# A change to a kernel

A Trainium2 kernel in Tile. Each change is traced through the code before it is run; then its result is given, and at the end why.

## The inputs

From the reference program:

~~~python
D_MODEL = 1024
BATCH = 1
SEQ = 2048
DEPTH = 1
CHUNK = 64
N_LEFT_CHUNKS = 8
BAND = (N_LEFT_CHUNKS + 1) * CHUNK
A_HEADS = 8
A_HEAD_DIM = 64
A_WIDTH = A_HEADS * A_HEAD_DIM
REL_CLIP = 256
B_HEADS = 8
B_HEAD_DIM = 64
B_WIDTH = B_HEADS * B_HEAD_DIM
IDX_HEADS = 8
IDX_DIM = 32
TOPK_MAX = 256
Q_BLOCK = 128
ROPE_THETA = 500000.0
ROT_DIM_B = B_HEAD_DIM // 4
ROT_DIM_IDX = IDX_DIM // 4
EPS = 1e-6
NEG = -1e30
SPLIT_SIZES = (
    A_WIDTH, A_WIDTH, A_WIDTH, A_WIDTH,
    B_WIDTH, B_HEAD_DIM, B_HEAD_DIM, B_WIDTH,
    IDX_HEADS * IDX_DIM, IDX_DIM, IDX_HEADS,
    D_MODEL, D_MODEL,
)
IN_WIDTH = sum(SPLIT_SIZES)
kernel_name = "hybrid_chunked_relpos_dsa_gated_block"
_drawn_inputs = setup_inputs
def setup_inputs(seed: int = 0) -> dict:
    key = jax.random.key(seed)
    ks = jax.random.split(key, 10)
    nrm = jax.random.normal
    return {
        "x": nrm(ks[0], (BATCH, SEQ, D_MODEL), jnp.float32),
        "norm_gain": 1.0 + 0.05 * nrm(ks[1], (DEPTH, D_MODEL), jnp.float32),
        "w_in": nrm(ks[2], (DEPTH, D_MODEL, IN_WIDTH), jnp.float32) * D_MODEL ** -0.5,
        "b_merge": 0.05 * nrm(ks[3], (DEPTH, 2, D_MODEL), jnp.float32),
        "rel_bias": 0.2 * nrm(ks[4], (DEPTH, A_HEADS, 2 * REL_CLIP + 1), jnp.float32),
        "w_branch_a": nrm(ks[5], (DEPTH, A_WIDTH, D_MODEL), jnp.float32) * A_WIDTH ** -0.5,
        "w_branch_b": nrm(ks[6], (DEPTH, B_WIDTH, D_MODEL), jnp.float32) * B_WIDTH ** -0.5,
        "w_out": nrm(ks[7], (DEPTH, D_MODEL, D_MODEL), jnp.float32) * D_MODEL ** -0.5,
        "final_norm_gain": 1.0 + 0.05 * nrm(ks[8], (D_MODEL,), jnp.float32),
    }
def setup_inputs(seed=0):
    import zlib
    import numpy as np
    out = dict(_drawn_inputs(seed))
    spreads = {}
    factors = {'norm_gain': 5.638, 'b_merge': 8.0, 'rel_bias': 8.0}
    for name, (base, spread) in spreads.items():
        noise = np.random.default_rng([zlib.crc32(name.encode()), seed]).standard_normal(out[name].shape)
        drawn = base * np.exp(spread * noise) if base else spread * noise
        out[name] = __import__('jax').numpy.asarray(drawn.astype(out[name].dtype))
    for name, factor in factors.items():
        out[name] = (out[name] * factor).astype(out[name].dtype)
    return out
~~~

## The kernel

This version passes the check below. Parts that the changes do not touch are left out, as marked.

~~~python
from contextlib import ExitStack
import concourse.bass as bass
import concourse.tile as tile
from concourse import mybir
from concourse._compat import with_exitstack
from concourse.masks import make_identity
F32 = mybir.dt.float32
F32R = mybir.dt.float32r
BF16 = mybir.dt.bfloat16
I32 = mybir.dt.int32
I16 = mybir.dt.int16
U16 = mybir.dt.uint16
I8 = mybir.dt.int8
AF = mybir.ActivationFunctionType
OP = mybir.AluOpType
PSUM = bass.MemoryType.PSUM
DRAM = bass.MemoryType.DRAM
S = 2048
D = 1024
KT = D // 128
NT = S // 128
NG = S // 512
H = 8
HD = 64
TOPK = 256
WT = 288
EPS = 1e-6
FAR = 1e30
LGC = 1.0
YB = {"a": 1, "b": 1}
EVERY, MODE = 3, 1
PFB = 1
EARLY = 400
KVO = 6
ROUNDS = 2
OPEN = 142
SGB, TYB = 1, 1
ACC3 = 99
BLOCKS = [2, 4, 5, 6, 7, 8, 9, 10, 11, 12, 13, 14, 15, 3]
PUMP = 4300
SQD = (2,)
FIRST = (2, 4)
SB, HB = 2, 3
WK, WAT = 5, 1
SPL, LEAD = 96, 8
CA_, CB_, TAILB = 26, 9, 260
NEWTON, HALVES = 3, 2
GATE, OFF = 1, 60.0
BI0 = 10
PH, AOF, ASP, BSP = 2, 1, 2, 4
WE = False
QUADS = "qb zb zb qb zb zb ka za za za za ka gb gb qa ga ga qa"
QB, CTB, WSB = 1, 2, 5
W2AT = (2, 0)
TPE, LOE = "gpsimd", "vector"
FMAX = 3.4028234663852886e38
OUT = -2e38
SLOTS = [2048, 1696, 1792, 1920]
PASSES = 8
FADE = 0.8
WIDE = 0.8
SEL0, TOL = 252.0, 4.0
UNITS = [(n, c) for n, k in (("zb", 4), ("za", 4), ("gb", 2), ("ga", 2), ("qb", 2), ("va", 2), ("ka", 2), ("qa", 2))
         for c in range(k)]
def quantile(p):
    from statistics import NormalDist
    return NormalDist().inv_cdf(p)
def tail(z):
    from statistics import NormalDist
    return 1.0 - NormalDist().cdf(z)
def f32(ap):
    return ap.bitcast(F32)
def pieces(n):
    w = [512] * (n // 512) + ([n % 512] if n % 512 else [])
    if len(w) > 1 and w[-1] < 256:
        w[-2:] = [w[-2] + w[-1] - 256, 256]
    return [(sum(w[:i]), w[i]) for i in range(len(w))]
@with_exitstack
def block_kernel(ctx: ExitStack, tc: tile.TileContext, io, dbg=None):
    nc = tc.nc
    x, out = io["x"], io["out"]
    def pool(name, **kw):
        if kw.get("space") != DRAM:
            kw["reuse_waits"] = "tile"
        return tc.tile_pool(name=name, bufs=kw.pop("bufs", 1), **kw)
    consts = ctx.enter_context(pool("consts"))
    dram = ctx.enter_context(pool("dram", space=DRAM))
    def scratch(name, shape, dt=F32):
        if dbg is not None and name in dbg:
            return nc.dram_tensor("dbg_" + name, shape, dt, kind="ExternalOutput").ap()
        return dram.tile(shape, dt, name=name)
# ... lines 92 to 103 left out
    sAD = [scratch(f"sAD{g}", [D, 512]) for g in range(NG)]
    sBD = [scratch(f"sBD{g}", [D, 512]) for g in range(NG)]
    biasD = [scratch(f"biasD{h}", [128, 640]) for h in range(H)]
    tD = scratch("tD", [NG, 128, KT, 512])
    mD = scratch("mD", [NG, 128, KT, 512])
    qD = [scratch(f"qD{u}", [3, 128, 512]) for u in range(len(UNITS))]
    ident = consts.tile([128, 128], F32, name="ident")
    make_identity(nc, ident)
    def rsqrt(pool_, v, tag, n=1):
        y = pool_.tile([128, n], I32, name=tag + "y", tag=tag + "y")
        a = pool_.tile([128, n], F32, name=tag + "a", tag=tag + "a")
# ... lines 115 to 127 left out
    xpool = phase_p.enter_context(pool("xT"))
    ev = phase_p.enter_context(pool("ev", bufs=2))
    a_st = phase_p.enter_context(ExitStack())
    apool = a_st.enter_context(pool("xA"))
    parts = {(s, h, z): (apool if s + h == 2 else xpool).tile([128, 4, 512], F32R, name=f"x{z}{s}{h}")
             for s in range(2) for h in range(2) for z in "hl"}
    class Rows:
        def __init__(self, s, z):
            self.halves = [parts[s, h, z] for h in range(2)]
        def __getitem__(self, i):
            return self.halves[i[1] // 4][(i[0], i[1] % 4) + tuple(i[2:])]
    xh, xl = ([Rows(s, z) for s in range(2)] for z in "hl")
    w_st = phase_p.enter_context(ExitStack())
    wpool = w_st.enter_context(pool("w", bufs=2))
    search_st = ExitStack()
    xpoolr = search_st.enter_context(pool("xTr", side="right"))
    bm = xpoolr.tile([128, 16], F32, name="bm")
    iw = xpoolr.tile([128, NT, H], F32, name="iw")
    ikT = xpoolr.tile([128, S], F32R, name="ikT")
    gcol = xpoolr.tile([128, KT], F32, name="gcol")
    roots = {g: xpoolr.tile([128, 512], F32, name=f"roots{g}") for g in (2, 3)}
    tk = search_st.enter_context(pool("tk", side="right"))
    psp = phase_p.enter_context(pool("psp", space=PSUM))
    SLOT = {0: 0, 1: 1, 2: 0, 3: 1}
    count_ = {}
    def rot(key, n):
        count_[key] = count_.get(key, -1) + 1
        return count_[key] % n
    wcur = {}
    stage = [(wpool, 2, 2)]
    def prep(u, gate=None, at=None):
        if (at or u) in wcur:
            return
        wt = wpool.tile([128, 2, KT, WT], F32R, name="wt", tag="wt")
        if UNITS[u][0] == "va":
            st = stage[-1][0].tile([128, KT, 32], F32, name="wst", tag="wst", bufs=stage[-1][2])
            nc.sync.dma_start(st, io["wV"][UNITS[u][1]])
            nc.scalar.activation(wt[:, 0, :, 256:288], st, AF.Copy)
            nc.gpsimd.tensor_tensor(wt[:, 1, :, 256:288], st, f32(wt[:, 0, :, 256:288]), op=OP.subtract)
        for c in range(2):
            pl, n, bufs = stage[-1]
            for k in range(0, KT, n):
                st = pl.tile([128, n, 128], F32, name="wst", tag="wst", bufs=bufs)
                if gate is not None:
                    nc.gpsimd.tensor_copy(st[:, 0, 0:1], gate)
                nc.sync.dma_start(st, io["wP"][u, c, :, k:k + n, :])
                hi = wt[:, 0, k:k + n, c * 128:(c + 1) * 128]
                nc.scalar.activation(hi, st, AF.Copy)
                nc.gpsimd.tensor_tensor(wt[:, 1, k:k + n, c * 128:(c + 1) * 128], st, f32(hi), op=OP.subtract)
        wcur[at or u] = wt
    def mm3(acc, pairs, first=True, last=True):
        n = len(pairs) * 3
        i = 0
        for (ah, al), (bh, bl) in pairs:
            for a, b in ((ah, bh), (ah, bl), (al, bh)):
                nc.tensor.matmul(acc, a, b, start=(first and i == 0), stop=(last and i == n - 1),
                                 **({} if first and last else {"skip_group_check": True}))
                i += 1
    ones = xpoolr.tile([128, 1], F32, name="ones")
    nc.gpsimd.memset(ones, 1.0)
    psl = search_st.enter_context(pool("psl", space=PSUM, side="right"))
    def split_x(s, k, src, root):
        nc.vector.scalar_tensor_tensor(src, src, gcol[:, k:k + 1], root, op0=OP.mult, op1=OP.mult)
        nc.scalar.activation(xh[s][:, k], src, AF.Copy)
        nc.vector.tensor_tensor(xl[s][:, k], src, f32(xh[s][:, k]), op=OP.subtract)
    with ExitStack() as ph:
        xp = ph.enter_context(pool("xp"))
        ps = ph.enter_context(pool("psx", space=PSUM))
        order = [2, 3, 0, 1]
        all_ = slice(0, 512)
        halves = (slice(0, 256), slice(256, 512))
        xw = wpool.tile([128, 2, KT, WT], F32R, name="xw", tag="wt")
        x32 = [f32(xw).rearrange("p a k n -> p (a k n)")[:, :KT * 512].rearrange("p (k n) -> p k n", k=KT),
               xp.tile([128, KT, 512], F32, name="x32")]
        w01 = wpool.tile([128, 2, KT, WT], F32R, name="w01", tag="wt")
        w2 = xp.tile([128, 2, KT, 128], F32R, name="w2")
        work = tk.tile([128, 4, 512], F32, name="work", tag="sc0")
        more = tk.tile([128, 3, 512], F32, name="more", tag="sc1")
# ... lines 206 to 208 left out
        ss = xp.tile([128, 16], F32, name="ss")
        def w_of(m):
            return (w2[:, 0], w2[:, 1]) if m == 2 else (w01[:, 0, :, m * 128:m * 128 + 128],
                                                        w01[:, 1, :, m * 128:m * 128 + 128])
        def load_x(i, k0, k1, c=all_):
            nc.sync.dma_start(x32[i % 2][:, k0:k1, c], io["xT"][order[i]][:, k0:k1, c])
        def load_w(m, k):
            st = xp.tile([128, 2, 128], F32, name="wis", tag="wis", bufs=6)
            nc.sync.dma_start(st, io["wI"][m][:, k:k + 2, :])
            hi, lo = (w[:, k:k + 2] for w in w_of(m))
            nc.scalar.activation(hi, st, AF.Copy)
            (nc.gpsimd if m else nc.vector).tensor_tensor(lo, st, f32(hi), op=OP.subtract)
        def split_u(i, c=all_):
            s, src = SLOT[order[i]], x32[i % 2]
            for k in range(KT):
                nc.scalar.activation(xh[s][:, k, c], src[:, k, c], AF.Copy, scale=gcol[:, k:k + 1])
                nc.vector.scalar_tensor_tensor(xl[s][:, k, c], src[:, k, c], gcol[:, k:k + 1], f32(xh[s][:, k, c]),
                                               op0=OP.mult, op1=OP.subtract)
        rows_ = {}
        def load_rows(i):
            for j in range(4):
                n = rot("rows", 9)
                t = 4 * order[i] + j
                pl, tag, bufs = ((tk, "gt", 2), (tk, "iqT", 2), (xp, "xr", 2), (xp, "e", 3))[min(n // 2, 3)]
                rows_[i, j] = pl.tile([128, D], F32, name="xrow", tag=tag, bufs=bufs)
                nc.sync.dma_start(rows_[i, j], x[t * 128:(t + 1) * 128, :])
        def squares(i):
            for j in range(4):
                xr = rows_.pop((i, j))
                if j % 2 and i in SQD:
                    nc.vector.tensor_tensor_reduce(xr, xr, xr, 1.0, 0.0, OP.mult, OP.add, accum_out=ss[:, 4 * i + j:4 * i + j + 1])
                else:
                    nc.scalar.activation(xr, xr, AF.Square, accum_out=ss[:, 4 * i + j:4 * i + j + 1])
        inv_ = {}
        def root_columns(i, n):
            v = xp.tile([128, 4 * n], F32, name="v4", tag=f"v{n}{i}")
            nc.vector.tensor_scalar(v, ss[:, 4 * i:4 * i + 4 * n], 1.0 / D, EPS, op0=OP.mult, op1=OP.add)
            r = rsqrt(xp, v, f"rs{n}{i}", 4 * n)
            for z in range(n):
                inv_[i + z] = r[:, 4 * z:4 * z + 4]
        def root_rows(i):
            tr = psl.tile([128, 512], F32, name="trr", tag="lg1")
            for j in range(4):
                nc.tensor.transpose(tr[:, j * 128:j * 128 + 128], inv_[i][:, j:j + 1].to_broadcast([128, 128]), ident)
            nc.scalar.activation(roots_[order[i]], tr, AF.Copy)
        accs, aa = {}, {}
        def chain(i, m, c=all_):
            s_ = SLOT[order[i]]
            if (i, m) not in accs:
                n = rot("first", 7)
                accs[i, m] = (psp, psp, ps, ps, ps, psl, psl)[n].tile([128, 512], F32, name="xa",
                                                                       tag=f"acc{n}" if n < 5 else ("lg0", "ptr0")[n - 5])
            w_ = w_of(m)
            mm3(accs[i, m][:, c], [((w_[0][:, k], w_[1][:, k]), (xh[s_][:, k, c], xl[s_][:, k, c])) for k in range(KT)])
        def evac_i(i, m):
            g = order[i]
            cols = slice(g * 512, g * 512 + 512)
            R, acc = roots_[g], accs.pop((i, m))
            src = acc
            if m == 0:
                cs = xp.tile([128, 2, 512], F32, name="cs", tag="cs")
                nc.sync.dma_start(cs, io["csI"][:, :, cols])
                if i < 2:
                    nc.gpsimd.tensor_tensor(cs, cs, R[:, None, :].to_broadcast([128, 2, 512]), op=OP.mult)
                src = aa[i] = ev.tile([128, 512], F32, name="ea", tag="ef")
                nc.vector.tensor_tensor(src, acc, cs[:, 0], op=OP.mult)
                nc.vector.tensor_tensor(rt[64:128], acc[0:64], cs[0:64, 1], op=OP.mult)
                nc.vector.tensor_tensor(rt[0:64], acc[64:128], cs[64:128, 1], op=OP.mult)
                nc.vector.tensor_tensor(src, src, rt, op=OP.add)
            elif i < 2:
                src = more[:, m]
                nc.vector.tensor_tensor(src, acc, R, op=OP.mult)
            e = xp.tile([128, 2, 512], F32R, name="e", tag="e", bufs=3)
            nc.scalar.activation(e[:, 0], src, AF.Copy)
            nc.vector.tensor_tensor(e[:, 1], src, f32(e[:, 0]), op=OP.subtract)
            q, kb, ik = (t.rearrange("z r n -> r z n")[:, :, cols] for t in (iqD, kB, ikD))
            for dst, r0, r1 in (((ik[0:24], 40, 64), (ik[24:32], 104, 112), (q[0:32], 0, 32), (q[192:224], 64, 96),
                                 (kb[0:8], 32, 40), (kb[8:16], 96, 104)),
                                ((q[32:160], 0, 128),),
                                ((q[160:192], 0, 32), (q[224:256], 32, 64), (kb[16:64], 64, 112)))[m]:
                nc.sync.dma_start(dst, f32(e[r0:r1]))
            if m == 0 and i % 2:
                half = slice(1024, 2048) if i == 1 else slice(0, 1024)
                for a in range(4):
                    nc.sync.dma_start(f32(ikT[32 * a:32 * a + 32, half]), ikD[a // 2][:, half])
        def weights_t(i):
            g = order[i]
            tr = psl.tile([128, 4, 128], F32, name="trw", tag="lg1")
            for j in range(4):
                nc.tensor.transpose(tr[:, j], aa[i][:, j * 128:j * 128 + 128], ident)
            nc.scalar.activation(iw[:, 4 * g:4 * g + 4, :], tr[:, :, 112:120], AF.Copy, scale=0.0625)
        nc.sync.dma_start(gcol, io["g1"])
        for k in range(0, KT, 2):
            load_x(0, k, k + 2, halves[0])
# ... lines 303 to 307 left out
        def load_all(i):
            for k in range(0, KT, 2):
                load_x(i, k, k + 2)
        def scaled(i):
            for k in range(KT):
                split_x(SLOT[order[i]], k, x32[i % 2][:, k], roots_[order[i]])
        def roots_of(i):
            root_columns(i, 1)
            root_rows(i)
        load_all(1)
        load_rows(2)
# ... lines 319 to 322 left out
        for h_ in halves:
            for m in range(3):
                chain(0, m, h_)
        split_u(1)
        squares(2)
        roots_of(2)
        load_rows(3)
        load_all(3)
        load_rows(1)
        squares(0)
        roots_of(0)
        for m in range(3):
            chain(1, m)
        scaled(2)
        for m in range(3):
            evac_i(0, m)
        weights_t(0)
        for m in range(3):
            chain(2, m)
        squares(3)
        roots_of(3)
        squares(1)
        roots_of(1)
        scaled(3)
        prep(0)
        for m in range(3):
            evac_i(1, m)
        weights_t(1)
        for m in range(3):
            evac_i(2, m)
        for m in range(3):
            chain(3, m)
        weights_t(2)
        for m in range(3):
            evac_i(3, m)
        weights_t(3)
    ph = phase_p
    evl = search_st.enter_context(pool("evl", bufs=2, side="right"))
    stage.append((evl, 4, WSB))
    tkl = search_st.enter_context(pool("tkl", side="right"))
    psz = ph.enter_context(pool("psz", space=PSUM))
    psy = search_st.enter_context(pool("psy", space=PSUM))
    pairs = [BLOCKS[i:i + 2] for i in range(0, len(BLOCKS), 2)]
    seed = xpoolr.tile([128, len(pairs), 6, 2], F32, name="seed")
    nc.gpsimd.memset(seed, 0.0)
    inv = xpoolr.tile([128, len(pairs), 2], F32, name="inv")
# ... lines 369 to 377 left out
    steps8 = xpoolr.tile([128, 8], F32, name="steps8")
    for i in range(8):
        nc.gpsimd.memset(steps8[:, i:i + 1], i + 0.5 - TOL)
    over = xpoolr.tile([128, NT], F32, name="over")
    nc.gpsimd.memset(over, 0.0)
    k7 = xpoolr.tile([128, 1], I16, name="k7")
# ... lines 384 to 386 left out
    def load_iq(b):
        iqs[b] = tk.tile([128, H, 128], F32R, name="iqT", tag="iqT", bufs=2)
        for a in range(4):
            nc.sync.dma_start(f32(iqs[b][a * 32:a * 32 + 32]),
                              iqD[a % 2].rearrange("(d h) n -> d h n", h=H)[:, :, b * 128:b * 128 + 128])
    load_iq(BLOCKS[0])
    def logits():
        for b in BLOCKS:
            n = 128 * (b + 1)
            while len(open_) >= 4:
                yield None
            open_.add(b)
            iqT = iqs.pop(b)
            if b != BLOCKS[-1]:
                load_iq(BLOCKS[BLOCKS.index(b) + 1])
            sn = rot("sc", 4)
            sc = (tk, tk, tkl, tkl)[sn].tile([128, SLOTS[sn]], F32, name="sc", tag=f"sc{sn}")
            for hf in range(2):
                for c0, w in pieces(n):
                    o_ = sc[:, c0:c0 + w]
                    for h in range(hf * 4, hf * 4 + 4):
                        ln = rot("lg", 5)
                        lg = (psl, psl, psl, psy, psy)[ln].tile([128, 512], F32, name="lg", tag=("lg0", "lg1", "ptr0", "lg2", "ptr1")[ln])
                        nc.tensor.matmul(lg[:, :w], iqT[:, h, :], ikT[:, c0:c0 + w], start=True, stop=True)
                        lg = lg[:, :w]
                        nc.scalar.activation(lg, lg, AF.Relu)
                        wv = iw[:, b, h:h + 1]
                        if h == 0:
                            nc.vector.tensor_scalar(o_, lg, wv, 0.0, op0=OP.mult, op1=OP.add)
                        else:
                            nc.vector.scalar_tensor_tensor(o_, lg, wv, o_, op0=OP.mult, op1=OP.add)
                        yield 120 + w * 1.11
            nc.vector.memset(sc[0:64, n - 64:n], OUT)
            nc.sync.dma_start(scD[b, :, :n], sc[:, :n])
            scores[b] = sc[:, :n]
            ready.append(b)
    def count(src, thr, op, o, acc):
        nc.vector.tensor_scalar(o, src, thr, 0.0, op0=op, op1=OP.add, accum_out=acc)
    def search():
        for p, pr in enumerate(pairs):
# ... lines 427 to 430 left out
            A = n.index(max(n))
            st = tk.tile([128, 6, 2], F32, name="st", tag="st")
            sm = tk.tile([128, 12, 2], F32, name="sm", tag="sm")
            mk = tk.tile([128, 2, 2], I32, name="msk", tag="msk")
# ... lines 435 to 437 left out
            for k in range(2):
                for j, f_ in enumerate((AF.Copy, AF.Square)):
                    jk = tk.tile([128, S], BF16, name="jk", tag="gt", bufs=2)
# ... lines 441 to 458 left out
            for i in range(PASSES - 1):
                jk = tk.tile([128, S], I8, name="jk8", tag="jk8")[:, :n[A]]
                nc.scalar.activation(jk, sc[A], AF.Sign, bias=st[:, 0, A:A + 1], scale=-1.0, accum_out=sgn[:, A:A + 1])
                D = 1 - A
                jk = tk.tile([128, S], BF16, name="jk", tag="gt", bufs=2)[:, :n[D]]
# ... lines 464 to 480 left out
            for k, b in enumerate(pr):
                jk = tk.tile([128, S], BF16, name="jk", tag="gt", bufs=2)[:, :n[k]]
# ... lines 483 to 487 left out
                v8 = tk.tile([128, 2, 8], F32, name="v8", tag="v8")
# ... lines 489 to 494 left out
                far = tk.tile([128, S], BF16, name="far", tag="gt", bufs=2)[:, :n[k]]
# ... lines 496 to 499 left out
    def search_again():
        bad = tk.tile([128, NT + 1], F32, name="bad", tag="bad")
# ... lines 502 to 504 left out
        total = psl.tile([128, 512], F32, name="lg", tag="lg0")[0:1, 0:1]
        nc.tensor.matmul(total, bad[:, NT:NT + 1], ones, start=True, stop=True)
        flag = xpoolr.tile([128, 1], I32, name="flag")
# ... lines 508 to 514 left out
    def bits_of(b):
        n = 128 * (b + 1)
        sc = tk.tile([128, SLOTS[0]], F32, name="sc", tag="sc0")[:, :n]
        nc.gpsimd.dma_start(sc, scD[b, :, :n])
        sm = tk.tile([128, 8], F32, name="smb", tag="smb")
        cnt, T, t1, tb, cand, need = (sm[:, j:j + 1] for j in range(6))
        half = sc.bitcast(I16).rearrange("p (n t) -> p n t", t=2)
        hi, lo, eq = (q.tile([128, S], I16, name="i16" + t, tag=t)[:, :n]
                      for q, t in ((tk, "sc1"), (tkl, "sc2"), (tkl, "sc3")))
        junk = tk.tile([128, S], I16, name="junk16", tag="gt", bufs=2)[:, :n]
# ... lines 525 to 528 left out
        for part, src, first, want in ((0, hi, 0.0, float(TOPK)), (1, lou, 32768.0, need)):
            nc.vector.memset(cand, first)
            for i in reversed(range(16)):
                count(src, cand, OP.is_ge, junk, cnt)
                nc.vector.tensor_scalar(tb, cnt, want, -float(1 << i), op0=OP.is_lt, op1=OP.mult)
                nc.vector.scalar_tensor_tensor(cand, tb, float((1 << i) // 2), cand, op0=OP.add, op1=OP.add)
            if part == 0:
                s16, t16 = (tk.tile([128, 2], I16, name=q, tag=q) for q in ("s16", "t16"))
                v16 = tk.tile([128, 2], I16, name="v16", tag="v16")
# ... lines 538 to 546 left out
        gt = tk.tile([128, S], BF16, name="gt", tag="gt", bufs=2)[:, :n]
        cs = tk.tile([128, S], I16, name="cs", tag="gt", bufs=2)[:, :n]
# ... lines 549 to 551 left out
        nc.vector.tensor_tensor_scan(cs, eq, eq, 0.0, op0=OP.add, op1=OP.bypass)
        nc.vector.scalar_tensor_tensor(eq, cs, t1, eq, op0=OP.is_le, op1=OP.mult)
# ... lines 554 to 556 left out
    nc.sync.dma_start(bm, io["bm"])
# ... lines 558 to 560 left out
    def pump(budget):
        owed[0] += budget
        stuck = set()
        while threads and owed[0] > 0 and len(stuck) < len(threads):
# ... lines 565 to 567 left out
            except StopIteration:
                del threads[t]
                continue
            if cost is None:
                stuck.add(t)
                continue
            stuck.clear()
            owed[0] -= cost
# ... lines 576 to 580 left out
    def bias_half(j, gate):
        h, half = j // 2, j % 2
        c_ = slice(half * 320, half * 320 + 320)
        bt = ev.tile([128, 320], F32, name="bt", tag="ef")
        nc.gpsimd.tensor_copy(bt[:, 0:1], gate)
        nc.sync.dma_start(bt, io["bias"][h][:, c_])
        nc.gpsimd.tensor_scalar(bt, bt, -1.0, None, op0=OP.mult)
        if half:
            nc.gpsimd.memset(bt[0:64, 256:320], FAR)
        else:
            nc.gpsimd.memset(bt[64:128, 0:64], FAR)
        nc.sync.dma_start(biasD[h][:, c_], bt)
    def hl_tile(tag):
        if early_:
            return ev.tile([128, 512], F32R, name=tag + "t", tag="ef")
        return evl.tile([128, 512], F32R, name=tag, tag=tag)
    early_ = []
    def evac(kind, ct, g, acc, own=None):
        cols = slice(g * 512, (g + 1) * 512)
        rows = slice(ct * 128, ct * 128 + 128)
        if kind in ("ga", "gb"):
            e = f32(own) if own is not None else ev.tile([128, 512], F32, name="ef", tag="ef")
# ... lines 603 to 605 left out
        if kind in ("za", "zb"):
            j = ct + (8 if kind == "zb" else 0)
            e = f32(own) if own is not None else ev.tile([128, 512], F32, name="ef", tag="ef")
            nc.scalar.activation(e, acc, AF.Sigmoid, bias=bm[:, j:j + 1])
            nc.sync.dma_start((sAD if kind == "za" else sBD)[g][rows], e)
            return
        dst = {"qa": qA, "ka": kA, "qb": qB}[kind][g]
        scl = 1.0 if kind == "ka" else -0.125
        src = acc
        if kind == "qb" and ct == 0:
            tb = evl.tile([128, 2, 512], F32, name="cst", tag="cst", bufs=1)
            nc.sync.dma_start(tb, io["csQ"][:, :, cols])
            a = f32(own) if own is not None else ev.tile([128, 512], F32, name="ra", tag="ef")
            bt = ev.tile([128, 512], F32, name="rb", tag="ef")
# ... lines 620 to 631 left out
    def evac_v(c, g, o, acc):
        vv = ev.tile([128, 2, 32], F32R, name="vvt", tag="ef") if early_ else evl.tile([128, 2, 32], F32R, name="vv", tag="vv")
        nc.scalar.activation(vv[:, 0], acc[:, 256:288], AF.Copy)
        nc.vector.tensor_tensor(vv[:, 1], acc[:, 256:288], f32(vv[:, 0]), op=OP.subtract)
        nc.sync.dma_start(vB[:, 4 * g + o, :].rearrange("p (l c d) -> p c l d", l=2, c=2)[:, c], f32(vv))
        acc = acc[:, 0:256]
        e = hl_tile("eh").rearrange("p (h l d) -> p h l d", h=4, l=2)
        v = acc.rearrange("p (h d) -> p h d", h=4)
        nc.scalar.activation(e[:, :, 0, :], v, AF.Copy)
        nc.vector.tensor_tensor(e[:, :, 1, :], v, f32(e[:, :, 0, :]), op=OP.subtract)
        nc.sync.dma_start(vA[g][o * 128:(o + 1) * 128, c * 4:c * 4 + 4], f32(e))
    nu = len(UNITS)
    a_, b_ = nu - 2, nu - 1
    of = {k: [u for u in range(nu) if UNITS[u][0] == k] for k in dict(UNITS)}
# ... lines 646 to 657 left out
    after = {}
# ... lines 659 to 677 left out
    def open_late():
# ... lines 679 to 686 left out
        kBt = att.tile([128, 2, S], F32R, name="kBt")
        vBt = att.tile([128, NT, 128], F32R, name="vBt")
        mk01 = att.tile([128, 2, 256], BF16, name="mk01")
# ... lines 690 to 692 left out
    def y_of(m, G):
        if (m, G) not in ys:
            ys[m, G] = [(dna if m == "a" else dn).tile([128, 4, 512], F32R, name=f"y{m}{i}", tag=f"y{m}{i}", bufs=1)
                        for i in range(2)]
        return ys[m, G]
    def next_p():
        i = rot("P", 3 if late else 2)
        return (wp_, wp_, wp2)[i].tile([128, 4096], F32, name="P", tag=f"P{i}")
    def next_pt(shape):
        i = rot("pt", 3 if late else 2)
        return (pe, pe, pl_ps)[i].tile(shape, F32, name="pt", tag=f"pt{i}")
    def next_o(shape):
        i = rot("O", 2 if late else 1)
        return (pe, pl_ps)[i].tile(shape, F32, name="O", tag=f"O{i}")
    def next_s():
        i = rot("s", 2)
        return pe.tile([128, 512], F32, name="s", tag=f"s{i}")
    def softmax_piece(ps_, add, first, dst, mx):
        nc.vector.tensor_tensor_reduce(dst, ps_, add, 1.0, FMAX if first else mx, OP.add, OP.min, accum_out=mx)
    turn = [PH]
    def split(hi, lo, src, n):
        turn[0] += 1
        if MODE == 3:
            c = n * SPL // 128
            nc.scalar.activation(hi, src, AF.Copy)
            pf = wk.tile([128, 512], F32, name="pf", tag="pf", bufs=PFB)[:, :n - c]
# ... lines 719 to 721 left out
        elif EVERY and turn[0] % EVERY == 0:
            pf = wk.tile([128, 512], F32, name="pf", tag="pf", bufs=PFB)[:, :n]
# ... lines 724 to 733 left out
    def load_a(G, h):
        base = max(0, 4 * G - 4)
        q = ld.tile([128, 2, 512], F32R, name="qs", tag="qs")
# ... lines 737 to 739 left out
        kk = ld.tile([128, 1024], F32R, name="kk", tag="kk")
        v = ld.tile([128, 8, 128], F32R, name="vs", tag="vs")
# ... lines 742 to 744 left out
        bias = ld.tile([128, 640], F32, name="bias", tag="bias")
        nc.sync.dma_start(bias, biasD[h])
        return base, q, kk, v, bias
    def a_unit(G, h):
        st = {}
        def loads():
            st["ld"] = load_a(G, h)
            if h % 2 == 0:
                sg = ld.tile([128, 512], F32, name="sg", tag="sg", bufs=SGB)
                nc.sync.dma_start(sg, gAD[G][(h // 2) * 128:(h // 2) * 128 + 128])
                shared["sg", "a", h // 2] = sg
        def one():
            base, q, kk, v, bias = st["ld"]
            P = next_p()
            P = P[:, :2560].rearrange("p (j n) -> p j n", j=4)
            st["P"] = P
            mx = shared["mx"] = sml.tile([128, 4], F32, name="mx", tag="mx", bufs=4)
            if h % 2 == 0:
                shared["sum", "a", h // 2] = sml.tile([128, 2, 4], F32, name="sum", tag="sum", bufs=4)
# ... lines 764 to 780 left out
        def two():
            base, q, kk, v, bias = st["ld"]
            P = st["P"]
            O = next_o([128, 512])
# ... lines 785 to 801 left out
            for p_ in packs:
# ... lines 803 to 809 left out
                ph_ = wk.tile([128, 512], F32R, name="pth", tag="pth", bufs=HB)
                pl_ = wk.tile([128, 512], F32R, name="ptl", tag="ptl", bufs=HB)
# ... lines 812 to 822 left out
            ty = wy.tile([128, 512], F32, name="ty", tag="ty", bufs=TYB)
            if h % 2 == 0:
                shared["y"] = wy.tile([128, 512], F32, name="y", tag="y")
# ... lines 826 to 835 left out
    def finish(m, G, pair, y, sm, sg, cols):
        n = 4
        nc.vector.reciprocal(sm, sm)
        rb = wz.tile([128, n, 2, HD], F32, name="rb", tag="rb", bufs=1)
# ... lines 840 to 849 left out
    def b_unit(b, u):
        n = 128 * (b + 1)
        st = {}
        def loads():
            if u == 0:
                q = ldb.tile([128, H, 128], F32R, name="qsB", tag="qsB")
                nc.sync.dma_start(f32(q), qB[b // 4].rearrange("l r h n -> (l r) h n")[:, :, (b % 4) * 128:(b % 4 + 1) * 128])
                sg = ldb.tile([128, 4, 128], F32, name="sgB", tag="sgB")
                nc.sync.dma_start(sg, gBD[b // 4].rearrange("(c p) n -> p c n", p=128)[:, :, (b % 4) * 128:(b % 4 + 1) * 128])
                if b < 2:
                    mk = mk01[:, b, :]
                else:
                    mk = ldb.tile([128, S], BF16, name="mk", tag="mk")
                    nc.sync.dma_start(mk[:, :n], mskD[b, :, :n])
                shared["b", b] = (q, sg, mk)
        def one():
            q, sg, mk = shared["b", b]
            P = next_p().rearrange("p (a n) -> p a n", a=2)
            mx = shared["mx"] = sml.tile([128, 4], F32, name="mx", tag="mx", bufs=4)
            st["P"], st["sum"] = P, shared.setdefault(("sumB", b, u // 2), sml.tile([128, 4], F32, name="sumB", tag="sumB", bufs=3)) if u % 2 == 0 else shared["sumB", b, u // 2]
# ... lines 870 to 879 left out
        def two():
            P = st["P"]
            if u % 2 == 0:
                shared["OB"] = next_o([128, 4, 128])
            O = shared["OB"]
            o_ = O[:, (u % 2) * 2:(u % 2) * 2 + 2, :].rearrange("p a n -> p (a n)")
            for kt in range(0, b + 1, 2):
# ... lines 887 to 891 left out
                ph_ = wk.tile([128, 2, 256], F32R, name="pth", tag="pth", bufs=HB)
                pl_ = wk.tile([128, 2, 256], F32R, name="ptl", tag="ptl", bufs=HB)
# ... lines 894 to 901 left out
            if u % 2 == 1:
                q, sg, mk = shared["b", b]
                ty = wy.tile([128, 2, 128], F32, name="tyb", tag="ty", bufs=TYB)
                y = wy.tile([128, 2, 128], F32, name="yb", tag="y")
# ... lines 906 to 911 left out
                rb = wz.tile([128, 4, HD], F32, name="rbb", tag="rb", bufs=1)
# ... lines 913 to 927 left out
    def branch(m, G, c):
        rows = slice(c * 128, (c + 1) * 128)
        st = dn.tile([128, 4, 128], F32, name="dst", tag="dst", bufs=1)
        nc.sync.dma_start(st, io["wA" if m == "a" else "wB"][c])
        wt = dn.tile([128, 2, 4, 128], F32R, name="dw", tag="dw", bufs=1)
        nc.scalar.activation(wt[:, 0], st, AF.Copy)
        nc.gpsimd.tensor_tensor(wt[:, 1], st, f32(wt[:, 0]), op=OP.subtract)
        sg = dn.tile([128, 512], F32, name="sig", tag="sig")
        nc.sync.dma_start(sg, (sAD if m == "a" else sBD)[G][rows])
        acc = psd.tile([128, 512], F32, name="d", tag="d", bufs=1)
        mm3(acc, [((wt[:, 0, k, :], wt[:, 1, k, :]), (y_of(m, G)[0][:, k, :], y_of(m, G)[1][:, k, :])) for k in range(4)])
        t_ = dn.tile([128, 512], F32, name="dt", tag="dt")
        nc.vector.tensor_tensor(t_, acc, sg, op=OP.mult)
# ... lines 941 to 944 left out
        ta = dn.tile([128, 512], F32, name="ta", tag="ta")
# ... lines 946 to 948 left out
    def drain(g):
        for _ in g:
            pass
# ... lines 952 to 966 left out
    at = {z: i for i, z in enumerate(seq)}
# ... lines 968 to 978 left out
    def load_w(k, pair=None, one_=None, tags=(("dst", 1), ("dst", 1)), e=None):
        hi, lo = pair if pair else (one_[:, 0], one_[:, 1])
        for hf in range(2):
            c_ = slice(hf * 512, hf * 512 + 512)
            st = dn.tile([128, 512], F32, name="ost", tag=tags[hf][0], bufs=tags[hf][1])
            nc.sync.dma_start(st, io["wO"][:, k, c_])
            if e:
                e.tensor_copy(hi[:, c_], st)
            else:
                nc.scalar.activation(hi[:, c_], st, AF.Copy)
            (e or nc.vector).tensor_tensor(lo[:, c_], st, f32(hi[:, c_]), op=OP.subtract)
        ws[k] = hi, lo
# ... lines 991 to 993 left out
    def early(k):
        if k < 3:
            tag = ("qs", "kk", "vs")[k]
            load_w(k, pair=[ld.tile([128, D], F32R, name="wos" + p_, tag=tag) for p_ in "hl"], e=WE and nc.gpsimd)
        else:
            load_w(k, one_=dna.tile([128, 2, D], F32R, name="wosy", tag=f"ya{k - 3}", bufs=1), e=WE and nc.gpsimd)
    mts = {}
    def load_m(t):
        mts[t] = wp_.tile([128, 2, KT, 256], F32R, name="mm", tag=f"P{(t // 2) % 2}")
        g, o = divmod(t, 4)
        for k in range(0, KT, 2):
            mf = dn.tile([128, 2, 256], F32, name="mf", tag="ta")
            nc.sync.dma_start(mf, mD[g, :, k:k + 2, o * 128:o * 128 + 256])
            nc.scalar.activation(mts[t][:, 0, k:k + 2], mf, AF.Copy)
            (nc.vector if t < 2 else nc.gpsimd).tensor_tensor(mts[t][:, 1, k:k + 2], mf, f32(mts[t][:, 0, k:k + 2]), op=OP.subtract)
    def load_kv(g):
        if g and GATE:
            nc.gpsimd.tensor_copy(kBt[:, 0, g * 512:g * 512 + 1], shared["mx"][:, 0:1])
            nc.gpsimd.tensor_copy(vBt[:, 4 * g, 0:1], shared["mx"][:, 0:1])
        for a in range(2):
            nc.sync.dma_start(f32(kBt[a * 64:a * 64 + 64, :, g * 512:g * 512 + 512]),
                              kB.rearrange("l d n -> d l n")[:, :, g * 512:g * 512 + 512])
        nc.sync.dma_start(f32(vBt[:, 4 * g:4 * g + 4, :]), vB[:, 4 * g:4 * g + 4, :])
# ... lines 1017 to 1043 left out
    due, paused = [0.0, 0.0], []
    def tick(x):
        due[1] += x
        if threads:
            pump(PUMP * x)
        elif due[1] > OPEN:
            if not early_:
                open_early()
            due[0] += x * ROUNDS
            while due[0] >= 1 and not paused:
                due[0] -= 1
                if next(att_gen) == "late":
                    paused.append(1)
    again = []
    def norm_again(g):
        def part(k):
            xs = tkl.tile([128, 2, 512], F32, name="xs", tag="xs", bufs=2)
            nc.sync.dma_start(xs, io["xT"][g][:, k:k + 2, :])
            for z in range(2):
                split_x(SLOT[g], k + z, xs[:, z], roots[g])
        return [lambda k=k: part(k) for k in range(0, KT, 2)]
    def next_acc(i):
        n = rot("acc", 3 if 1 < i < ACC3 else 2)
        return (psp, psp, psz)[n].tile([128, 512], F32, name="acc", tag=f"acc{n}")
    def block(s, h):
        return lambda k: (xh[s][:, 4 * h + k], xl[s][:, 4 * h + k])
    A11, A12, A21, A22 = block(0, 0), block(0, 1), block(1, 0), block(1, 1)
    def combine(dst, a, b, op, k):
        (ah, al), (bh, bl), (dh, dl) = a(k), b(k), dst(k)
        t, t2 = (evl.tile([128, 512], F32, name="ct", tag="ct", bufs=CTB) for _ in range(2))
        nc.gpsimd.tensor_tensor(t, f32(ah), f32(bh), op=op)
        nc.vector.tensor_tensor(t2, f32(al), f32(bl), op=op)
        nc.vector.tensor_tensor(t, t, t2, op=OP.add)
        nc.scalar.activation(dh, t, AF.Copy)
        nc.vector.tensor_tensor(dl, t, f32(dh), op=OP.subtract)
    unit_ = []
    def signs(z):
        if not unit_:
            unit_.append(tkl.tile([128, 2, 512], F32R, name="unit", tag="xs", bufs=2)[:, :, 0:128])
            for i in range(2):
                nc.gpsimd.tensor_scalar(unit_[0][:, i], ident, 1.0 - 2.0 * i, None, op0=OP.mult)
        return unit_[0][:, z]
    def combine_pe(dst, a, b, z, k, free):
        n = (count_["acc"] + 1 + (k % 2 if free == 2 else 0)) % 3
        acc = (psp, psp, psz)[n].tile([128, 512], F32, name="cm", tag=f"acc{n}")
        for i, (w, x_) in enumerate(((0, a(k)[0]), (0, a(k)[1]), (z, b(k)[0]), (z, b(k)[1]))):
            nc.tensor.matmul(acc, signs(w), x_, start=(i == 0), stop=(i == 3))
        dh, dl = dst(k)
        nc.scalar.activation(dh, acc, AF.Copy)
        nc.vector.tensor_tensor(dl, acc, f32(dh), op=OP.subtract)
    def blocks_of(wt, n):
        return wt.rearrange("p z k n -> p z (k n)")[:, :, :n * 512].rearrange("p z (b k n) -> p z b k n", b=n, k=4)
    def split_w(W, st, k):
        nc.scalar.activation(W[:, 0, :, k], st, AF.Copy)
        getattr(nc, LOE).tensor_tensor(W[:, 1, :, k], st, f32(W[:, 0, :, k]), op=OP.subtract)
    def prep_one(u, at):
        wt = wpool.tile([128, 2, KT, WT], F32R, name="wt", tag="wt")
        W = blocks_of(wt, 4)
        e = getattr(nc, TPE)
        for k in range(4):
            st = evl.tile([128, 4, 128], F32, name="wst", tag="wst", bufs=stage[-1][2])
            nc.sync.dma_start(st, io["wS"][u, k])
            e.tensor_tensor(st[:, 2], st[:, 3], st[:, 2], op=OP.subtract)
            e.tensor_tensor(st[:, 3], st[:, 2], st[:, 1], op=OP.add)
            e.tensor_tensor(st[:, 3], st[:, 0], st[:, 3], op=OP.subtract)
            split_w(W, st, k)
        wcur[at] = W
    def product(acc, W, b, x_, first, last):
        mm3(acc, [((W[:, 0, b, k], W[:, 1, b, k]), x_(k)) for k in range(4)], first, last)
    def first_half(u, W):
        kind, c2 = UNITS[u]
        a, b = next_acc(5), next_acc(5)
        p1, s, d = (evl.tile([128, 512], F32, name=f"q{z}", tag=f"q{z}", bufs=QB) for z in range(3))
# ... lines 1117 to 1131 left out
    for i, (how, r_, u, g) in enumerate(jobs):
        kind, c2 = UNITS[u]
        wt, s_ = wcur[r_], SLOT[g]
        if how == "one":
            for n, _ in enumerate(first_half(u, wt)):
                if u == quads[-1] and n == 1:
                    for k in range(4):
                        combine_pe(A21, A22, A21, 1, k, 1)
                tick(0.5)
        for c in range(0 if how == "one" else 4 if kind == "va" else 2):
            acc = next_acc(i)
            if kind == "va":
                c_ = slice(c * 128, c * 128 + 128)
                mm3(acc[:, :WT], [((xh[s_][:, k, c_], xl[s_][:, k, c_]), (wt[:, 0, k, :], wt[:, 1, k, :]))
                                  for k in range(KT)])
                evac_v(c2, g, c, acc[:, :WT])
                for _ in range(1):
                    if again:
                        again.pop(0)()
                tick(0.5)
            else:
                w_ = slice(c * 128, c * 128 + 128)
                mm3(acc, [((wt[:, 0, k, w_], wt[:, 1, k, w_]), (xh[s_][:, k, :], xl[s_][:, k, :]))
                          for k in range(KT)])
                evac(kind, c2 * 2 + c, g, acc)
                for _ in range(2):
                    if again:
                        again.pop(0)()
                tick(1)
        if i in range(BI0, BI0 + 16):
            bias_half(i - BI0, f32(wt[:, 1, KT - 1, 255:256]))
# ... lines 1163 to 1166 left out
        for n in after.get(i, []):
            if n < nu:
                prep(n)
            elif n < 2 * nu:
                prep(n - nu, at=n)
            else:
                while again:
# ... lines 1174 to 1177 left out
    def prep_two(q):
        u = quads[q]
        wt = w2.tile([128, 2, 3, 4, 128], F32R, name="wt2", tag="wt2", bufs=3)
        W = [wt[:, :, z] for z in range(3)]
        e = getattr(nc, TPE)
        for k in range(4):
            if (q, k) < W2AT:
                st = evl.tile([128, 4, 128], F32, name="wst", tag="wst", bufs=stage[-1][2])[:, 0:3]
            else:
                st = w2.tile([128, 3, 128], F32, name="wst2", tag="wst2", bufs=4)
            nc.sync.dma_start(st, io["wS"][u, k, :, 1:4])
            e.tensor_tensor(st[:, 1], st[:, 1], st[:, 0], op=OP.subtract)
            e.tensor_tensor(st[:, 0], st[:, 2], st[:, 1], op=OP.subtract)
            split_w(wt, st, k)
        second.setdefault(q, [None, None, None])[0] = W
    def load_sums(q):
        second.setdefault(q, [None, None, None])[1] = [w2.tile([128, 512], F32R, name="part", tag=f"p{z}", bufs=2) for z in range(3)]
        for z in range(3):
            nc.sync.dma_start(f32(second[q][1][z]), qD[quads[q]][(2, 1, 0)[z]])
    def part(q, z):
        u = quads[q]
        kind, c2 = UNITS[u]
        W, sums, acc = second[q]
        if z == 0:
            acc = second[q][2] = next_acc(5)
        mm3(acc, [((W[z][:, 0, k], W[z][:, 1, k]), (A21, A11, A12)[z](k)) for k in range(4)], z == 0, z == 2)
        s = sums[z]
        nc.vector.tensor_tensor(f32(s), acc, f32(s), op=OP.add)
        evac(kind, c2 * 2 + (z > 0), 2 if z == 2 else 3, f32(s), own=s)
        tick(0.5)
# ... lines 1208 to 1241 left out
    with ExitStack() as ph:
        wo = ph.enter_context(pool("wo"))
        hp = ph.enter_context(pool("hp", bufs=2))
        for k in range(WK, KT):
            load_w(k, one_=wo.tile([128, 2, D], F32R, name=f"wos{k}"),
                   tags=((("sig", 2), ("sig", 2)), (("dt", 2), ("dt", 2)), (("dst", 1), ("dst", 1)))[(KT - 1 - k) % 3])
        g2 = wo.tile([128, D], F32, name="g2")
        nc.sync.dma_start(g2, bass.AP(tensor=io["g2"].tensor, offset=io["g2"].offset, ap=[[0, 128], [1, D]]))
        xrs, accs = {}, {}
        def load_r(t):
            xrs[t] = hp.tile([128, D], F32, name="xr", tag="xr")
            nc.sync.dma_start(xrs[t], x[t * 128:(t + 1) * 128, :])
        def product(t, hf, k0, k1):
            m, o = mts[t - t % 2], t % 2 * 128
            if k0 == 0:
                n = (2 * t + hf) % 4
                accs[t, hf] = pe.tile([128, 512], F32, name="po", tag=("s0", "s1", "pt0", "pt1")[n])
            n_ = slice(hf * 512, hf * 512 + 512)
            i = 0
            for k in range(k0, k1):
                mh, ml = (m[:, z, k, o:o + 128] for z in range(2))
                for a, b in ((mh, ws[k][0]), (mh, ws[k][1]), (ml, ws[k][0])):
                    nc.tensor.matmul(accs[t, hf], a, b[:, n_], start=(k == 0 and i == 0), stop=(k == KT - 1 and i == 2))
                    i = (i + 1) % 3
# ... lines 1266 to 1270 left out
        for t in range(NT):
# ... lines 1272 to 1278 left out
            hh = hp.tile([128, D], F32, name="hh", tag="hh")
            ss = hp.tile([128, 2], F32, name="ss2", tag="ss2")
# ... lines 1281 to 1285 left out
            v = hp.tile([128, 1], F32, name="vr", tag="vr")
# ... lines 1287 to 1330 left out
    def table(half):
        inv = (500000.0 ** (-np.arange(half, dtype=f) / f(half)).astype(np.float64)).astype(f)
        ang = np.arange(S, dtype=f)[:, None] * inv[None]
        return np.cos(ang).astype(f), np.sin(ang).astype(f)
# ... lines 1335 to 1342 left out
def program(arrays, dbg=None):
    import concourse.bacc as bacc
    nc = bacc.Bacc("TRN2", target_bir_lowering=False, num_devices=1)
    io = {n: nc.dram_tensor(n, a.shape, mybir.dt.from_np(a.dtype), kind="ExternalInput").ap() for n, a in arrays.items()}
    io["out"] = nc.dram_tensor("out", (S, D), F32, kind="ExternalOutput").ap()
    with tile.TileContext(nc, schedule_with_timeline_sim=True) as tc:
        block_kernel(tc, io, dbg)
    return nc
def kernel(**inputs):
    from concourse.bass_utils import run_bass_kernel_spmd
    arrays = layouts(inputs)
    nc = program(arrays)
    r = run_bass_kernel_spmd(nc, [arrays], core_ids=[0])
    return r.results[0]["out"].reshape(1, S, D)
~~~

## The check

Each version is built for the chip and then run in the instruction-level simulator with its race detector on. The run must end, and the outputs must be finite and agree with the reference within bounds. A version can fail by a data race, a semaphore race, a deadlock, NaN or inf, wrong values, a read of memory that it has not written, or a refusal by the build. The simulator fills memory that was never written with NaN and refuses most reads of bytes that still belong to an earlier tile. Tile gives a tile its slot at its first write; tiles of one tag take their slots in the order in which the code first writes them, while other ready work may be reordered; a deadlock over slots is found when the kernel is built.

## Change 1, to the kernel above

~~~diff
--- before.py
+++ after.py
@@ -155,7 +155,7 @@
         return count_[key] % n
     wcur = {}
     stage = [(wpool, 2, 2)]
-    def prep(u, gate=None, at=None):
+    def prep(u, gate=None, at=None, via=None):
         if (at or u) in wcur:
             return
         wt = wpool.tile([128, 2, KT, WT], F32R, name="wt", tag="wt")
@@ -165,9 +165,9 @@
             nc.scalar.activation(wt[:, 0, :, 256:288], st, AF.Copy)
             nc.gpsimd.tensor_tensor(wt[:, 1, :, 256:288], st, f32(wt[:, 0, :, 256:288]), op=OP.subtract)
         for c in range(2):
-            pl, n, bufs = stage[-1]
+            pl, n, bufs = via or stage[-1]
             for k in range(0, KT, n):
-                st = pl.tile([128, n, 128], F32, name="wst", tag="wst", bufs=bufs)
+                st = pl.tile([128, n, 128], F32, name="wst", tag="wis" if via else "wst", bufs=bufs)
                 if gate is not None:
                     nc.gpsimd.tensor_copy(st[:, 0, 0:1], gate)
                 nc.sync.dma_start(st, io["wP"][u, c, :, k:k + n, :])
@@ -298,6 +298,7 @@
                 nc.tensor.transpose(tr[:, j], aa[i][:, j * 128:j * 128 + 128], ident)
             nc.scalar.activation(iw[:, 4 * g:4 * g + 4, :], tr[:, :, 112:120], AF.Copy, scale=0.0625)
         nc.sync.dma_start(gcol, io["g1"])
+        nc.sync.dma_start(bm, io["bm"])
         for k in range(0, KT, 2):
             load_x(0, k, k + 2, halves[0])
             load_w(0, k)
@@ -334,21 +335,32 @@
         for m in range(3):
             chain(1, m)
         scaled(2)
+        prep(0, via=(xp, 2, 6))
         for m in range(3):
             evac_i(0, m)
         weights_t(0)
-        for m in range(3):
-            chain(2, m)
         squares(3)
-        roots_of(3)
+        root_columns(3, 1)
+        chain(2, 1)
+        chain(2, 0)
+        root_rows(3)
+        chain(2, 2)
+        evac_i(2, 1)
+        scaled(3)
+        for c in range(2):
+            acc = (ps, psp)[c].tile([128, 512], F32, name="xa", tag=("acc2", "acc0")[c])
+            c_ = slice(c * 128, c * 128 + 128)
+            mm3(acc, [((wcur[0][:, 0, k, c_], wcur[0][:, 1, k, c_]), (xh[0][:, k], xl[0][:, k])) for k in range(KT)])
+            e = ev.tile([128, 512], F32, name="ef", tag="ef")
+            nc.scalar.activation(e, acc, AF.Sigmoid, bias=bm[:, 8 + c:9 + c])
+            nc.sync.dma_start(sBD[0][c_], e)
+        rot("first", 7)
         squares(1)
         roots_of(1)
-        scaled(3)
-        prep(0)
         for m in range(3):
             evac_i(1, m)
         weights_t(1)
-        for m in range(3):
+        for m in (0, 2):
             evac_i(2, m)
         for m in range(3):
             chain(3, m)
@@ -554,7 +566,6 @@
         nc.vector.tensor_tensor(gt, gt, eq, op=OP.add)
         nc.vector.tensor_scalar(gt, gt, -1.0, -FAR, op0=OP.add, op1=OP.mult)
         nc.gpsimd.dma_start(mskD[b, :, :n], gt)
-    nc.sync.dma_start(bm, io["bm"])
     threads = {0: logits(), 1: search()}
     clock = {0: 0.0, 1: 0.0}
     owed = [0.0]
@@ -1139,6 +1150,9 @@
                         combine_pe(A21, A22, A21, 1, k, 1)
                 tick(0.5)
         for c in range(0 if how == "one" else 4 if kind == "va" else 2):
+            if i == 0:
+                tick(1)
+                continue
             acc = next_acc(i)
             if kind == "va":
                 c_ = slice(c * 128, c * 128 + 128)
~~~

### Trace

1. The hunks, in order.
- `prep` gains `via`, which picks the staging pool, chunk and bufs, and switches the tag to "wis".
- `bm` is loaded beside `gcol`, and its later load is removed.
- `prep(0, via=(xp, 2, 6))` moves to just after `scaled(2)`. It touches wpool tag "wt" and xp tag "wis".
- The chains for i=2 run in order 1, 0, 2, with `root_columns(3, 1)` and `root_rows(3)` around them and `evac_i(2, 1)` early. `scaled(3)` also comes early.
- Two new products go into ps "acc2" and psp "acc0", through ev tag "ef", to `sBD[0]`.
- An extra `rot("first", 7)` is added, and `evac_i(2, m)` is left for m 0 and 2.
- Job 0's body becomes `tick(1)` and `continue`.

2. The `via` staging. Does the "wis" tile match? `load_w` uses `[128, 2, 128]` F32 with bufs=6, and `via` gives n=2, so `[128, 2, 128]` with bufs=6. UNITS[0] is ("zb", 0), so the "va" branch is skipped. Columns 0:256 of `wt` are written for all k 0..7, and the products read only 0:128 and 128:256. Shape and coverage agree.

3. The "wt" slot. wpool has two bufs: `xw` takes the first and `w01` the second, so prep's `wt` is the third tile and needs `xw` released. `xw` backs `x32[0]`, used for i=0 and i=2. Its last printed reader is `scaled(2)`, directly before the moved call. i=3 uses `x32[1]`. The slot comes free without any later code.

4. `bm`. It is allocated in xpoolr before this phase and its DMA is now traced ahead of everything. The new reads are `bm[:, 8 + c:9 + c]`, columns 8 and 9, which match `j = ct + 8` in `evac` for zb with ct 0 and 1. The bytes are written, by that name, before the read.

5. The x operands of the new products: `xh[0]`, `xl[0]`. SLOT[0] = 0, and `order[2]` = 0, so `scaled(2)` puts group 0 in slot 0. `scaled(3)` writes slot 1, whose earlier readers `chain(1, m)` are traced before it. So group 0 is what `sBD[0]` should get. `scaled(3)` needs `roots_[1]`, from `root_rows(3)`, which is traced first, with `inv_[3]` from `root_columns(3, 1)` after `squares(3)`.

6. The PSUM tags of the chains. `rot("first", 7)` starts at 0, and all twelve (i, m) chains are printed.
- i=0, m 0,1,2: n = 0, 1, 2, that is psp acc0, psp acc1, ps acc2.
- i=1, m 0,1,2: n = 3, 4, 5, that is ps acc3, ps acc4, psl lg0.
- i=2 in the new order: `chain(2, 1)` n=6, psl ptr0; `chain(2, 0)` n=7%7=0, psp acc0; `chain(2, 2)` n=1, psp acc1.
The extra `rot` consumes n=2, so i=3 gets 3, 4, 5: acc3, acc4, lg0, which `evac_i(1, m)` has emptied by then.
acc0, acc1 and acc2 of i=0 are read by `evac_i(0, m)`, which is traced before the i=2 chains. Those hand-overs go forward in the code.

7. The new accumulators. For c=0 the tile is ps "acc2"; its earlier owner is `accs[0, 2]`, read in `evac_i(0, 2)`. Free. For c=1 it is psp "acc0". Who holds that? By step 6 it is `accs[2, 0]`, written by `chain(2, 0)` a few lines above. pool psp has the default bufs=1, so there is one slot. Its readers are in `evac_i(2, 0)`, now in `for m in (0, 2): evac_i(2, m)`, after the products, after `squares(1)`, `roots_of(1)` and `evac_i(1, m)`. Only `evac_i(2, 1)` was moved ahead, and that frees ptr0, not acc0. So the first matmul of the c=1 product must wait for the readers traced later in `evac_i(2, 0)`.

8. That alone need not lock: other ready work may be reordered, and `evac_i(2, 0)` could run ahead of the waiting matmul. Can it? Its three readers of `acc` are
`nc.vector.tensor_tensor(src, acc, cs[:, 0], op=OP.mult)` and the two into `rt`. The first writes `src = aa[i] = ev.tile([128, 512], F32, name="ea", tag="ef")`. The new code also writes tag "ef": `e = ev.tile([128, 512], F32, name="ef", tag="ef")`, once for each c.

9. The order of first writes on ev "ef" (bufs=2): `aa[0]` in `evac_i(0, 0)`, then e for c=0, e for c=1, `aa[1]` in `evac_i(1, 0)`, `aa[2]` in `evac_i(2, 0)`, then `aa[3]`. Tiles of one tag are first written in code order, so `aa[2]` cannot be written before e for c=1.
- e for c=1 is first written by `nc.scalar.activation(e, acc, AF.Sigmoid, ...)`, which reads the c=1 product.
- The c=1 product needs the acc0 slot.
- The acc0 slot needs `accs[2, 0]` released, hence the vector multiply in `evac_i(2, 0)`.
- That multiply is the first write of `aa[2]`, which stands behind e for c=1.
The chain closes on itself. The two slots give no way round: `aa[0]` frees its slot after `weights_t(0)`, and e for c=0 frees its own after its DMA, but both then go to tiles standing behind e for c=1. In addition `evac_i(1, 0)` stands behind it too, for `aa[1]`, and its `cs` tile (xp bufs 1) precedes that of `evac_i(2, 0)`.

10. Could a different reading of the c=1 tag escape? The expression is `(ps, psp)[c]` with `("acc2", "acc0")[c]`, so c=1 gives psp and "acc0", precisely the pool and tag that `chain` builds from `f"acc{n}"` at n=0. The count does not depend on hidden lines unless one of them calls `rot("first")` or `chain`; every (i, m) has a printed call that allocates it in order, and the full-width chains would need such an extra call to shift anything. Lines 319 to 322 are left out, but the i=0 chains need the split that precedes them.

11. Remaining places. Job 0's skipped body drops two `next_acc` calls, which only shifts the rotation; each acc is written and read within its job. `again` is an empty list at that point. `bias_half` and `after` still find `wcur`; whether `jobs[0]` is unit 0 on group 0 is in left-out lines. ScalarE reading PSUM with a `[128,1]` bias is an ordinary ACTIVATE, and the output is SBUF. Between engines Tile places the waits for these accesses.

12. Weighing. Steps 7 to 9 give a slot cycle between psp "acc0" and ev "ef" that holds on any schedule, and it is met while the kernel is built, before any value is computed. No other step left a fault that would come earlier. The forecast is a deadlock over slots.

Verdict before the run: it deadlocks (chance of passing: 4 in 100).

### Result

The version deadlocked.

~~~text
DeadlockException: Deadlock detected!
Tile cs_950 (needed by I-951, InstDMACopy from kernel.py::270) is waiting for a slot of tag 'cs' (without tag= or offset=, a tile's tag is its name) of pool 'xp' (bufs=1); all of that tag's slots are held by cs_911.
Tile xa_857 (needed by I-858, InstMatmult from kernel.py::183) is waiting for a slot of tag 'acc0' of pool 'psp' (bufs=1); all of that tag's slots are held by xa_745.
Tile xa_972 (needed by I-973, InstMatmult from kernel.py::183) is waiting for a slot of tag 'acc3' of pool 'psx' (bufs=1); all of that tag's slots are held by xa_533.
Tile acc_1400 (needed by I-1401, InstMatmult from kernel.py::183) is waiting for a slot of tag 'acc1' of pool 'psp' (bufs=1); all of that tag's slots are held by xa_776.
If the tiles on a line above must be live at the same time, raise bufs= for their tag or give some of them another tag.
  line 1368, in kernel: nc = program(arrays)
  line 1362, in program: with tile.TileContext(nc, schedule_with_timeline_sim=True) as tc:
~~~

## Trying a fix

Steps 7 to 9 found it: `xa_857` is the c=1 product, and `xa_745`, holding psp "acc0", is `accs[2, 0]`. The `cs`, "acc3" and "acc1" lines queue behind it. The product needs a bank already released in code order: psl "ptr0", emptied by `evac_i(2, 1)`.

~~~diff
--- before.py
+++ after.py
@@ -349,5 +349,5 @@
         scaled(3)
         for c in range(2):
-            acc = (ps, psp)[c].tile([128, 512], F32, name="xa", tag=("acc2", "acc0")[c])
+            acc = (ps, psl)[c].tile([128, 512], F32, name="xa", tag=("acc2", "ptr0")[c])
             c_ = slice(c * 128, c * 128 + 128)
             mm3(acc, [((wcur[0][:, 0, k, c_], wcur[0][:, 1, k, c_]), (xh[0][:, k], xl[0][:, k])) for k in range(KT)])
~~~

The holder of "ptr0" is `accs[2, 1]`, whose readers in `evac_i(2, 1)` precede the product, so "ef" moves on to `aa[1]` and `aa[2]`. The extra `rot` keeps i=3 on "acc3", "acc4" and "lg0"; no later chain takes "ptr0". The tag and its [128, 512] shape already exist, so PSUM use stays equal. What remains is the left-out job list: job 0 must be unit 0 on group 0, or `sBD` gets wrong contents. Chance of passing: 87 in 100.

The patched version passed the check.

The run confirms that moving the c=1 product to psl "ptr0" removes the deadlock and leaves the checked values right; the patched version was not run on a chip. The patch cures the fault and keeps the whole change; its c=1 product now waits for the reads in `evac_i(2, 1)`. That job 0 is unit 0 on group 0 rests on left-out lines. The other hunks passed only together.

## Why change 1 failed

The rule that decides the case is the check's own: tiles of one tag are first written in code order, so ready work may be reordered but `aa[2]` cannot pass the c=1 `e` in tag "ef". The message shows the waits for slots; the "ef" leg comes from the code. Before the change `evac_i(0, m)` had emptied acc0 ahead of `chain(2, m)`, and no product stood between those chains and `evac_i(2, m)` that took acc0 or wrote an `e` in "ef".

On a chip. The build stops while the instructions are being ordered, so no program exists and nothing reaches a chip.

The trace in hindsight. Steps 7 to 9 decided it. The message confirms the acc0 wait, and the `cs` wait fits the remark in step 9 on `cs`.

Step 9 is false in one phrase: "both then go to tiles standing behind e for c=1". With bufs=2, `aa[0]` and the c=0 `e` take the two slots, so the c=1 `e`, third in order, takes the first one freed; only the other goes to a later tile. The cycle stands.

Step 4's "traced ahead of everything" is too wide: the identity, the memset of `ones` and the load of `gcol` are traced before the load of `bm`. What matters, that the load precedes the new reads, holds.

Step 11's `again` "is an empty list at that point" rests on left-out lines, as does job 0 being unit 0 on group 0, though the pass of the patched version gives no sign against either. No second fault showed in its run.

To carry over. When new work takes a slot of a tag that other code uses, recompute which tiles hold its slots. Check that a release is traced earlier, or that the release does not itself wait for the new work, whether for its result or through the order of first writes on another tag, as "ef" does here.
